# A change to a kernel

A Trainium2 kernel in Tile for eight cores. Each change is traced through the code before it is run; then its result is given, and at the end why.

## The inputs

From the reference program:

~~~python
D_MODEL = 1024
BATCH = 1
SEQ = 512
DEPTH = 2
GRID_W = 64
CTX_LEN = 256
Q_BLOCK = 128
ROPE_THETA = 10000.0
EPS = 1e-6
GQA_HEADS = 6
GQA_KV_HEADS = 2
GQA_HEAD_DIM = 64
GQA_WIDTH = GQA_HEADS * GQA_HEAD_DIM
DIFF_HEADS = 4
DIFF_QK_DIM = 32
DIFF_V_DIM = 64
DIFF_WIDTH = DIFF_HEADS * DIFF_V_DIM
MLA_HEADS = 6
MLA_NOPE = 64
MLA_ROPE = 32
MLA_V = 64
MLA_Q_RANK = 192
MLA_KV_RANK = 128
MLA_WIDTH = MLA_HEADS * MLA_V
MIX_WIDTH = GQA_WIDTH + DIFF_WIDTH + MLA_WIDTH
IN_SIZES = (
    GQA_HEADS * GQA_HEAD_DIM,
    GQA_KV_HEADS * GQA_HEAD_DIM,
    GQA_KV_HEADS * GQA_HEAD_DIM,
    2 * DIFF_HEADS * DIFF_QK_DIM,
    2 * DIFF_HEADS * DIFF_QK_DIM,
    DIFF_HEADS * DIFF_V_DIM,
    MLA_Q_RANK,
    MLA_KV_RANK,
    MLA_ROPE,
    GQA_WIDTH,
    DIFF_WIDTH,
    MLA_WIDTH,
)
IN_COLS = int(sum(IN_SIZES))
IN_SPLITS = tuple(int(s) for s in np.cumsum(IN_SIZES)[:-1])
DEEPNORM_ALPHA = (2.0 * DEPTH) ** 0.25
DEEPNORM_BETA = (8.0 * DEPTH) ** -0.25
def setup_float32(seed: int = 0) -> dict:
    key = jax.random.key(0)
    ks = jax.random.split(key, 21)
    def nrm(k, shape, s):
        return jax.random.normal(k, shape, jnp.float32) * s
    def gain(k, shape):
        return 1.0 + 0.02 * jax.random.normal(k, shape, jnp.float32)
    return {
        "x": nrm(ks[0], (BATCH, SEQ, D_MODEL), 1.0),
        "c": nrm(ks[1], (BATCH, D_MODEL), 1.0),
        "ctx": nrm(ks[2], (BATCH, CTX_LEN, D_MODEL), 1.0),
        "c_ctx": nrm(ks[3], (D_MODEL,), 1.0),
        "w_ada": nrm(ks[4], (DEPTH, D_MODEL, 3 * D_MODEL), 0.5 * D_MODEL ** -0.5),
        "b_ada": nrm(ks[5], (DEPTH, 3 * D_MODEL), 0.02),
        "w_in": nrm(ks[6], (DEPTH, D_MODEL, IN_COLS), D_MODEL ** -0.5),
        "gqa_q_g": gain(ks[7], (DEPTH, GQA_HEAD_DIM)),
        "gqa_k_g": gain(ks[8], (DEPTH, GQA_HEAD_DIM)),
        "diff_lq1": nrm(ks[9], (DEPTH, DIFF_QK_DIM), 0.1),
        "diff_lk1": nrm(ks[10], (DEPTH, DIFF_QK_DIM), 0.1),
        "diff_lq2": nrm(ks[11], (DEPTH, DIFF_QK_DIM), 0.1),
        "diff_lk2": nrm(ks[12], (DEPTH, DIFF_QK_DIM), 0.1),
        "diff_subln_g": gain(ks[13], (DEPTH, DIFF_V_DIM)),
        "mla_q_g": gain(ks[14], (DEPTH, MLA_Q_RANK)),
        "w_uq": nrm(ks[15], (DEPTH, MLA_Q_RANK, MLA_HEADS * (MLA_NOPE + MLA_ROPE)), MLA_Q_RANK ** -0.5),
        "mla_kv_g": gain(ks[16], (DEPTH, MLA_KV_RANK)),
        "w_ukv": nrm(ks[17], (DEPTH, MLA_KV_RANK, MLA_HEADS * (MLA_NOPE + MLA_V)), MLA_KV_RANK ** -0.5),
        "w_out": nrm(ks[18], (DEPTH, MIX_WIDTH, D_MODEL), DEEPNORM_BETA * MIX_WIDTH ** -0.5),
        "ln_g": gain(ks[19], (DEPTH, D_MODEL)),
        "ln_b": nrm(ks[20], (DEPTH, D_MODEL), 0.02),
    }
def setup_float32(seed=0):
    import zlib
    import numpy as np
    out = dict(_drawn_inputs(seed))
    spreads = {}
    factors = {'ctx': 6.198,
     'c_ctx': 3.474,
     'b_ada': 8.0,
     'gqa_q_g': 8.0,
     'gqa_k_g': 8.0,
     'diff_lq1': 8.0,
     'diff_lk1': 8.0,
     'diff_lq2': 8.0,
     'diff_lk2': 8.0,
     'diff_subln_g': 8.0,
     'mla_q_g': 8.0,
     'w_uq': 8.0,
     'mla_kv_g': 8.0,
     'w_ukv': 4.22}
    for name, (base, spread) in spreads.items():
        noise = np.random.default_rng([zlib.crc32(name.encode()), seed]).standard_normal(out[name].shape)
        drawn = base * np.exp(spread * noise) if base else spread * noise
        out[name] = __import__('jax').numpy.asarray(drawn.astype(out[name].dtype))
    for name, factor in factors.items():
        out[name] = (out[name] * factor).astype(out[name].dtype)
    return out
def setup_inputs():
    return {k: jnp.asarray(v).astype(jnp.bfloat16) for k, v in setup_float32(0).items()}
~~~

## The kernel

This version passes the check below. Parts that the changes do not touch are left out, as marked.

~~~python
import contextlib
import math
import numpy as np
import concourse.bass as bass
from concourse import mybir
F32 = mybir.dt.float32
BF = mybir.dt.bfloat16
FH = mybir.dt.float16
ALU = mybir.AluOpType
AF = mybir.ActivationFunctionType
AX = mybir.AxisListType
CORES = ("core_a", "core_b", "hbm")
# ... lines 13 to 15 left out
NT = 96
SRC = ((0, 64), (64, 96))
ET = mybir.EngineType
def input_shard_spec():
    return {
        "x": (None, CORES, None),
        "ctx": (None, CORES, None),
# ... lines 23 to 41 left out
def kernel(tc, ins, outs):
    nc = tc.nc
    V, A, G, T = nc.vector, nc.scalar, nc.gpsimd, nc.tensor
# ... lines 45 to 47 left out
    cp = es.enter_context(tc.tile_pool(name="cp", bufs=1))
    wp = es.enter_context(tc.tile_pool(name="wp", bufs=1))
    lp = es.enter_context(tc.tile_pool(name="lp", bufs=1))
    sp = es.enter_context(tc.tile_pool(name="sp", bufs=3))
    ps = es.enter_context(tc.psum_pool(name="ps", bufs=2))
    def psA(name, dt=F32):
        return ps.tile([128, 2, 512 if dt == F32 else 1024], dt, name=name, tag="A")
    def psT(name, dt=F32):
        return ps.tile([128, 512 if dt == F32 else 1024], dt, name=name, tag="T", bufs=1)
    def psH(name, dt=F32):
        return ps.tile([128, 512 if dt == F32 else 1024], dt, name=name, tag="H", bufs=1)
    def psO(name, dt=F32):
        return ps.tile([128, 512 if dt == F32 else 1024], dt, name=name, tag="O")
    def allgather(triples, stream):
        with tc.collective(replica_groups=groups, shared_outs=[t[0] for t in triples], sems=len(triples),
                           stream=stream) as cc:
            for sem, (dst, src, pat, sizes) in zip(cc.sems, triples):
                cc.remote_dma_broadcast_einops(dst, src, remote_sem=sem, repeat=pat, **({"sizes": sizes} if sizes else {}))
# ... lines 66 to 105 left out
    def load_g(i):
        dma(out=Wg[:], in_=win[i][:, :, 1760:2784])
# ... lines 108 to 113 left out
    def pace(after_ap, *tile_aps):
        for ap in tile_aps:
            G.tensor_copy(ap, after_ap)
# ... lines 117 to 120 left out
    dma(out=xb[64:96, :], in_=ins["ctx"][0])
# ... lines 122 to 128 left out
    G.memset(onesd[:], 1.0 / 256)
    ones1 = cp.tile([1, NT], BF, name="ones1")
    G.memset(ones1[:], 1.0)
    onet = cp.tile([128, 1], F32, name="onet")
    G.memset(onet[:], 1.0)
    epst = cp.tile([128, 1], F32, name="epst")
    G.memset(epst[:], EPS)
    QG = cp.tile([128, 6 * NT], FH, name="QG")
    V.memset(QG[:], 0.0)
# ... lines 138 to 156 left out
    def warm(n, bank=None):
        pw = (bank or psO)("pw")
        pw = pw[:, 0, :] if bank is psA else pw
        for _ in range(n):
            T.matmul(pw[:, 0:512], wrm[:, 0:128], wrm[:], start=True, stop=True)
    def split(src, hi, lo, eng=None):
        A.copy(hi, src)
        (eng or V).tensor_tensor(lo, src, hi, ALU.subtract)
    def rsqrt_act(out, in_, scale, p):
        A.activation(out, in_, AF.Ln, scale=scale, bias=epst[0:p, :])
        A.activation(out, out, AF.Exp, scale=-0.5)
    def sigmoid_act(out, in_, p):
        A.activation(out, in_, AF.Exp, scale=-1.0)
        A.activation(out, out, AF.Ln, bias=onet[0:p, :])
        A.activation(out, out, AF.Exp, scale=-1.0)
# ... lines 172 to 174 left out
    sigmoid_act(cf[:], pc[:, 0:16], 128)
    V.tensor_tensor(cf[:], cf[:], pc[:, 0:16], ALU.mult)
    csp = cp.tile([128, 2, 16], FH, name="csp")
    split(cf[:], csp[:, 0, :], csp[:, 1, :])
# ... lines 179 to 181 left out
    def mod_mm(i):
        hold0[i] = pm = psH(f"pm{i}")
        for t in range(3):
            o = pm[:, t * 4:t * 4 + 4]
            for k in range(8):
                T.matmul(o, wadas[i][:, k, t * 128:(t + 1) * 128], cview[:, k], start=(k == 0), stop=(k == 7))
    def mod_ev(i):
        pmv = hold0[i][:, 0:12].rearrange("p (t h s) -> p t h s", h=2, s=2)
        msum = cp.tile([128, 3, 2], F32, name=f"msum{i}")
        V.tensor_tensor(msum[:], pmv[:, :, 0, :], bada[:, i, :].unsqueeze(2).to_broadcast([128, 3, 2]), ALU.add)
        V.tensor_tensor(mmine[i][:], pmv[:, :, 1, :], msum[:], ALU.add)
# ... lines 193 to 205 left out
    def ln_finish(pst, n):
        mu2 = sp.tile([128, NT], F32, name="mu2", bufs=2)
        A.activation(mu2[:, 0:n], pst[:, 0:n], AF.Square, scale=0.25)
        mu = sp.tile([128, NT], F32, name="mu", bufs=2)
        A.mul(mu[:, 0:n], pst[:, 0:n], 0.25)
        va = sp.tile([128, NT], F32, name="va", bufs=2)
        V.scalar_tensor_tensor(va[:, 0:n], pst[:, n:2 * n], 4.0, mu2[:, 0:n], ALU.mult, ALU.subtract)
        V.tensor_scalar(va[:, 0:n], va[:, 0:n], 0.0, None, ALU.max)
        rs = sp.tile([128, NT], F32, name="rs", bufs=2)
        rsqrt_act(rs[:, 0:n], va[:, 0:n], 1.0, 128)
# ... lines 216 to 222 left out
    rsqrt_act(rs0[:], mv[:, 1:2], 1.0, NT)
    xh = lp.tile([NT, 1024], F32, name="xh", tag="U2")
    V.tensor_scalar(xh[:], xb[:], mv[:, 0:1], rs0[:], ALU.subtract, ALU.mult)
    warm(8)
    mod_mm(0)
# ... lines 228 to 231 left out
    mod_ev(0)
# ... lines 233 to 246 left out
    def make_tables(li, pcs):
# ... lines 248 to 260 left out
        A.copy(tb["kvg"][:], pcs[0:NT, a:b])
# ... lines 262 to 265 left out
    def make_tables2(li, pcl):
        lam_init = 0.8 - 0.6 * math.exp(-0.3 * li)
        tb["nlam"] = lp.tile([NT, 1], F32, name="nlam")
        lkv = sp.tile([NT, 64], F32, name="lkv", bufs=1)
        V.tensor_copy(lkv[:], pcl[0:NT, 64:128])
        lpr = sp.tile([NT, 2, 32], F32, name="lpr", bufs=1)
        V.tensor_tensor(lpr[:].rearrange("p a n -> p (a n)"), pcl[0:NT, 0:64], lkv[:], ALU.mult)
        ls = sp.tile([NT, 2], F32, name="ls")
        V.tensor_reduce(ls[:], lpr[:], AX.X, ALU.add)
        le = sp.tile([NT, 2], F32, name="le")
        A.activation(le[:], ls[:], AF.Exp)
        V.tensor_tensor(tb["nlam"][:], le[:, 1:2], le[:, 0:1], ALU.subtract)
# ... lines 278 to 282 left out
    def make_h(md, src, c0, c1, ctx_eng):
        sh, sc, _ = md
        n = c1 - c0
        for s, (ta, tb_) in enumerate(SRC):
# ... lines 287 to 289 left out
            e.tensor_tensor(o, src[:, :, ta:tb_], sc(c0, c1, s).unsqueeze(2).to_broadcast([128, n, w_]), ALU.mult)
            e.tensor_tensor(o, o, sh(c0, c1, s).unsqueeze(2).to_broadcast([128, n, w_]), ALU.add)
        A.copy(hh_[:, c0:c1, :], hf[:, c0:c1, :])
        G.tensor_tensor(hl_[:, c0:c1, :], hf[:, c0:c1, :], hh_[:, c0:c1, :], ALU.subtract)
    lnT = cp.tile([128, 32], F32, name="lnT")
    ax = cp.tile([128, 8, NT], F32, name="ax")
    def rope(dst, z, Ct, St, H, D, n):
        q = D // 4
        t1 = sp.tile([NT, 384], F32, name="rt1", bufs=2)
        t2 = sp.tile([NT, 384], F32, name="rt2", bufs=2)
# ... lines 300 to 307 left out
    def ssq(z, H, D, acc, n):
        junk = sp.tile([NT, 192], F32, name="junk", bufs=2)
        for h in range(H):
            A.activation(junk[0:n, 0:D], z[:, h * D:(h + 1) * D], AF.Square, accum_out=acc[:, h:h + 1])
    uqn = cp.tile([128, 2, 384], BF, name="uqn")
    wuk = cp.tile([128, 384], BF, name="wuk")
    hold = {}
    def weight_prep():
        G.tensor_copy(uqn[:].rearrange("p c (h d) -> p c h d", d=64),
                      wuq[:].rearrange("p c (h d) -> p c h d", d=96)[:, :, :, 0:64])
        pwk = psH("pwk", BF)
# ... lines 319 to 322 left out
        hold["pwk"] = pwk
    def weight_ev():
        A.copy(wuk[:], hold["pwk"][:, 0:384])
    for li in range(2):
        L1 = li == 0
        nq = NT if L1 else 64
# ... lines 329 to 331 left out
        if L1:
            pct, pct2 = tables_mm(0, psT("pcs")), tables_mm2(0, psH("pcl"))
            warm(4)
# ... lines 335 to 356 left out
        mqs = lp.tile([NT, 2, 192], FH, name="mqs")
        kss = sp.tile([NT, 4], F32, name="kss")
        krs = sp.tile([NT, 4], F32, name="krs")
        mKA = lp.tile([128, 5 * NT], FH, name="mKA")
        mKP = lp.tile([96, NT], FH, name="mKP")
        KA = lp.tile([128, 8, 3 * NT], FH, name="KA")
        KM = lp.tile([128, 8, 2 * NT], FH, name="KM")
        Vt = lp.tile([128, 6, 384], FH, name="Vt")
        Vm = lp.tile([128, 6, nv], FH, name=f"Vm{li}", tag="Vm")
        QS3 = lp.tile([NT, 256], FH, name="QS3")
        zqs = lp.tile([NT, 384], F32, name="zqs")
        ukvv = wukv[:].rearrange("p (h d) -> p h d", d=128)
        mq_t = [(c, (mqTa, mqTb)[c][:, j * nq:(j + 1) * nq]) for c in range(2) for j in range(2)]
        ssq(z1[:, 0:128], 2, 64, kss[:, 0:2], NT)
        rsqrt_act(krs[:, 0:2], kss[:, 0:2], 1.0 / 64, NT)
        rope(gk[:], z1[:, 0:128], tb["gCk"][:], tb["gSk"][:], 2, 64, NT)
        rope(KS[:, 1:3, :].rearrange("p a d -> p (a d)"), z2[:, 0:256], C32, S32, 8, 32, NT)
        V.tensor_tensor(KS[:, 0, :].rearrange("p (h d) -> p h d", d=64), gk[:].rearrange("p (h d) -> p h d", d=64),
                        krs[:, 0:2].unsqueeze(2).to_broadcast([NT, 2, 64]), ALU.mult)
        A.copy(mineA[:, 0:128], z1[:, 128:256])
        A.copy(mineA[:, 128:384], z2[:, 256:512])
        ptA = psT("ptA", FH)
        for s in (1, 2, 0):
            T.transpose(ptA[:, s * NT:(s + 1) * NT], KS[:, s, :], identh[0:NT, 0:NT])
        A.copy(mKA[:, 0:3 * NT], ptA[:, 0:3 * NT])
        allgather([(KA[:], mKA[:, 0:3 * NT], "R p f -> S p R f", None),
                   (Vt[:], mineA[:], "R (k t) c -> S (R t) k c", {"k": 6})], f"ka{li}")
        zq = psH("pzq")[0:nq, :]
        for k in range(8):
            T.matmul(zq[:, 0:384], hh_[:, k, 0:nq], Wq[:, k, 0:384], start=(k == 0), stop=(k == 7))
        rope(QS3[0:nq], zr[:, 0:256], C32s, S32s, 8, 32, nq)
        ssq(z3[:, 0:192], 1, 192, kss[:, 3:4], NT)
        ssq(z3[:, 192:320], 1, 128, kss[:, 2:3], NT)
        for a, b, w in ((2, 3, 128), (3, 4, 192)):
            A.activation(krs[:, a:b], kss[:, a:b], AF.Ln, scale=1.0 / w, bias=epst[0:NT, :])
        A.activation(krs[:, 2:4], krs[:, 2:4], AF.Exp, scale=-0.5)
        pt3 = psT("pt3", FH)
        for s in range(2):
            T.transpose(pt3[:, s * nq:(s + 1) * nq], QS3[0:nq, s * 128:(s + 1) * 128], identh[0:nq, 0:nq])
        warm(5, psA)
        p3v = pt3[:, 0:2 * nq].rearrange("p (s t) -> p s t", t=nq)
        rope(kpe[:], z3[:, 320:352], C32, S32, 1, 32, NT)
        for i in range(4):
            r = slice(32 * i, 32 * i + 32)
            V.tensor_copy(QD[r, 0:512].rearrange("p (s i t) -> p s i t", s=2, i=4)[:, :, i], p3v[r, :, 0:64])
        V.scalar_tensor_tensor(mqn[0:nq], z3[0:nq, 0:192], krs[0:nq, 3:4], tb["mqg"][0:nq], ALU.mult, ALU.mult)
        split(mqn[0:nq], mqs[0:nq, 0, :], mqs[0:nq, 1, :])
        A.copy(zqs[0:nq], zq[:, 0:384])
        V.scalar_tensor_tensor(kvn[:], z3[:, 192:320], krs[:, 2:3], tb["kvg"][:], ALU.mult, ALU.mult)
        split(kvn[:], KS[:, 3, :], KS[:, 4, :])
        split(kpe[:], KP[:, 0:32], KP[:, 32:64])
        G.tensor_copy(KP[:, 64:96], kpe[:])
        G.tensor_copy(mineB[:], KS[:, 3:5, :].rearrange("p a d -> p (a d)")[:, 0:nv])
        if L1:
            for i in range(4):
                r = slice(32 * i, 32 * i + 32)
                A.copy(QD[r, 512:768].rearrange("p (s i t) -> p s i t", s=2, i=4)[:, :, i], p3v[r, :, 64:96])
        def q0_pe():
            hold["pt4"] = pt4 = psT("pt4", FH)
            for j in range(2):
                T.transpose(pt4[:, j * nq:(j + 1) * nq], mqs[0:nq, j, 0:128], identh[0:nq, 0:nq])
            for j in range(2):
                T.transpose(pt4[0:64, (2 + j) * nq:(3 + j) * nq], mqs[0:nq, j, 128:192], identh[0:nq, 0:nq])
        def q0_ev():
            pt4 = hold["pt4"]
            V.tensor_copy(mqTa[:, 0:2 * nq], pt4[:, 0:2 * nq])
            V.tensor_copy(mqTb[0:64, 0:2 * nq], pt4[0:64, 2 * nq:4 * nq])
        def kb_pe():
            hold["ptB"] = ptB = psT("ptB", FH)
# ... lines 426 to 432 stand in the diff
            allgather([(KM[:], mKA[:, 3 * NT:5 * NT], "R p f -> S p R f", None),
                       (KPE[0:96], mKP[:], "R p f -> S p R f", None),
                       (Vm[:], mineB[:], "R (k t) c -> S (R t) k c", {"k": 6})], f"km{li}")
            if L1:
                pace(Vm[0:1, 0, 0:1], Wg[0:1, 0, 0:1])
                load_g(0)
                wadas[1] = load_wada(1)
                load_o(0)
        KAv = KA[:].rearrange("p r (s t) -> p r s t", t=NT)
        KMv = KM[:].rearrange("p r (s t) -> p r s t", t=NT)
        gq = lp.tile([NT, 384], F32, name="gq")
        gqt = lp.tile([NT, 384], F32, name="gqt")
        gqs = lp.tile([NT, 384], F32, name="gqs")
        qrs = sp.tile([NT, 6], F32, name="qrs")
        def gqa_pre():
            n = nq
            z = zqs[0:n]
            G.tensor_tensor(gqs[0:n], z, z, ALU.mult)
            g3 = gq[0:n].rearrange("p (h d) -> p h d", d=64)
            G.tensor_tensor(g3, z.rearrange("p (h d) -> p h d", d=64), tb["gCq"][0:n].unsqueeze(1).to_broadcast([n, 6, 64]), ALU.mult)
            t2v = gqt[0:n].rearrange("p (h f a q) -> p a h f q", h=6, f=2, a=2)
            zv = z.rearrange("p (h f a q) -> p a h f q", h=6, f=2, a=2)
            Sv = tb["gSq"][0:n].rearrange("p (f a q) -> p a f q", f=2, a=2)
            for ab in range(2):
                G.tensor_tensor(t2v[:, ab], zv[:, 1 - ab], Sv[:, ab].unsqueeze(1).to_broadcast([n, 6, 2, 16]), ALU.mult)
            G.tensor_tensor(gq[0:n], gq[0:n], gqt[0:n], ALU.add)
# ... lines 459 to 480 stand in the diff
        qnl = lp.tile([128, 3 * NT], FH, name="qnl")
        QAh = lp.tile([128, 6 * NT], FH, name="QAh")
        QAl = lp.tile([128, 6 * NT], FH, name="QAl")
        def mla_a_pe():
            uqv = wuq[:].rearrange("p c (h d) -> p c h d", d=96)
            hold["ppe"] = ppe = psO("ppe")
            hold["pnt"] = pnt = psO("pnt")
            for j in range(3):
                for n_, (c, l) in enumerate(mq_t):
# ... lines 490 to 497 stand in the diff
                for j in range(3):
# ... lines 499 to 520 stand in the diff
                A.copy(QP[0:96, 384:576].rearrange("p (h t) -> p h t", t=32), p5v[:, :, 64:96])
        GT = lp.tile([128, 2, 3 * NT], F32, name="GT")
        GB = lp.tile([NT, 256], F32, name="GB")
        def gate_T(j):
            pg = psH(f"pg{j}")
            for jj in range(3):
                c0 = jj * 128 + (640 if j else 0)
                o = pg[:, jj * nq:(jj + 1) * nq]
                hs = (hh_, hl_) if (L1 and j) else (hh_,)
                for k in range(8):
                    for n_, h in enumerate(hs):
# ... lines 532 to 551 stand in the diff
        def residual_prep():
            if L1:
                ptx = psH("ptx", BF)
                for k in range(8):
                    T.transpose(ptx[:, k * NT:(k + 1) * NT], xb[:, k * 128:(k + 1) * 128], identb[0:NT, 0:NT])
                hold["ptx"] = ptx
        def residual_ev():
            if L1:
                A.mul(ax[:], hold["ptx"][:, 0:8 * NT].rearrange("p (k t) -> p k t", t=NT), ALPHA)
        def lnT_pe():
            hold["pln"] = pln = psH("pln", BF)
            T.transpose(pln[:, 0:32], lnr[:], identb[0:32, 0:32])
        def lnT_ev():
            A.copy(lnT[:], hold["pln"][:, 0:32])
        def next_mods():
            if L1:
                malls[1] = mod_gather(1)
                pace(malls[1][0:1, 0, 0:1], Wkv[0:1, 0, 0:1], Wkv[0:1, 0, 256:257])
                load_kv(1, 0, 8)
                load_q(1)
        hhT = lp.tile([128, 8, NT], FH, name="hhT")
        hlT = lp.tile([128, 3, NT], FH, name="hlT")
        def keyord(kv, k0, k1):
            return kv.rearrange("p r (k t) -> p k r t", t=16)[:, k0:k1]
        def stage1(t):
            n, ctx = t["n"], t["ctx"]
            S = psA("S")
            if not ctx:
                for c in range(2):
                    ps_ = t["passes"]
                    for n_, (l, kv) in enumerate(ps_):
                        T.matmul(S[0:n, c, 0:384], l, keyord(kv, 3 * c, 3 * c + 3), start=(n_ == 0), stop=(n_ == len(ps_) - 1))
                Sv, nk, ax = S[0:n, :, 0:384], 768, AX.XY
            else:
                ps_ = t["passes"]
                for n_, (l, kv) in enumerate(ps_):
                    T.matmul(S[0:n, 0, 0:256], l, keyord(kv, 4, 6), start=(n_ == 0), stop=(n_ == len(ps_) - 1))
                Sv, nk, ax = S[0:n, 0, 0:256], 256, AX.X
            t["S"], t["nk"], t["ax"] = Sv, nk, ax
        def stage1m(t):
            n, Sv, nk, ax = t["n"], t["S"], t["nk"], t["ax"]
            mx = sp.tile([128, 1], F32, name="mx", bufs=4)
            V.tensor_reduce(mx[0:n], Sv, ax, ALU.max, negate=True)
            t["mx"] = mx
        def stage1e(t):
            n, Sv, nk, mx = t["n"], t["S"], t["nk"], t["mx"]
            P = sp.tile([128, 768], FH, name="P", bufs=3)
            l = sp.tile([128, 1], F32, name="l", bufs=4)
            Pd = P[0:n, 0:nk]
            if nk == 768:
                Pd = Pd.rearrange("p (a k) -> p a k", a=2)
            A.activation(Pd, Sv, AF.Exp, bias=mx[0:n], accum_out=l[0:n])
            t["P"], t["l"] = P, l
        def stage1b(t):
            n, P, l, nk = t["n"], t["P"], t["l"], t["nk"]
            nb = nk // 128
            t["nb"] = nb
            if "rl" in t:
                w = 32 if t["ctx"] else 64
                for a, o in enumerate(t["rl"]):
                    V.reciprocal(o, l[a * w:(a + 1) * w])
                t["Pn"] = P[0:n, 0:nk].rearrange("p (k f) -> p k f", f=128)
                return
            rl = sp.tile([128, 1], F32, name="rl", bufs=4)
            V.reciprocal(rl[0:n], l[0:n])
            Pn = sp.tile([128, 768], FH, name="Pn", bufs=3)
            V.tensor_scalar(Pn[0:n, 0:nk], P[0:n, 0:nk], rl[0:n], None, ALU.mult)
            t["Pn"] = Pn[0:n, 0:nk].rearrange("p (k f) -> p k f", f=128)
        def stage2(t):
            n, nb, Pn = t["n"], t["nb"], t["Pn"]
            pt = psT("ppt", FH)
            for kt in range(nb):
                T.transpose(pt[:, kt * n:(kt + 1) * n], Pn[:, kt], identh[0:n, 0:n])
            t["pt"] = pt
        def stage2e(t):
            n, nb, pt = t["n"], t["nb"], t["pt"]
            PT = sp.tile([128, 768], FH, name="PT", bufs=3)
            (V.tensor_copy if t["dve"] else A.copy)(PT[:, 0:nb * n], pt[:, 0:nb * n])
            t["PT"] = PT[:, 0:nb * n].rearrange("p (k q) -> p k q", q=n)
        def stage3(t):
            t["pv"](t["PT"], 4 if t["ctx"] else 0)
            if t.get("post"):
                t["post"]()
        def qcols(h0, nh, ctx):
            return (slice(None), slice(384 + h0 * 32, 384 + (h0 + nh) * 32) if ctx else slice(h0 * 64, (h0 + nh) * 64))
        acc = {}
        def gqa_tile(h0, nh, ctx):
            w = 32 if ctx else 64
            t0 = 64 if ctx else 0
            def pv(PT, k0):
                if "og" not in acc:
                    acc["og"] = psO("og")
                ogv = acc["og"][:, 0:3 * nq].rearrange("p (c t) -> p c t", t=nq)
                for a in range(nh):
                    h = h0 + a
                    b, g = (h % 2) * 64, h // 3
                    o = ogv[b:b + 64, h // 2, t0:t0 + w]
                    for kt in range(k0, 6):
                        T.matmul(o, Vt[:, kt, g * 64:g * 64 + 64], PT[:, kt - k0, a * w:(a + 1) * w],
                                 start=(kt == k0), stop=(kt == 5))
            return dict(n=nh * w, ctx=ctx, passes=[(QG[qcols(h0, nh, ctx)], KAv[:, :, 0, :])], pv=pv)
        def gqa_post():
            og = acc["og"]
            V.tensor_tensor(hhT[:, 0:3, 0:nq], og[:, 0:3 * nq].rearrange("p (c t) -> p c t", t=nq),
                            GT[:, 0, 0:3 * nq].rearrange("p (c t) -> p c t", t=nq), ALU.mult)
        RL = lp.tile([NT, 2, 4], F32, name="RL")
        def diff_tile(j, ctx):
            w = 32 if ctx else 64
            t0 = 64 if ctx else 0
            if ctx:
                lhs, slot, hs = QD[:, 512 + j * 128:640 + j * 128], 1 + j, range(4 * j, 4 * j + 4)
            else:
                lhs, slot, hs = QD[:, j * 128:(j + 1) * 128], 1 + j // 2, range(2 * j, 2 * j + 2)
            def pv(PT, k0):
                if "od" not in acc:
                    acc["od"] = psO("od")
                for a, hh in enumerate(hs):
                    hd, s = hh // 2, hh % 2
                    o = acc["od"][t0:t0 + w, s * 256 + hd * 64:s * 256 + hd * 64 + 64]
                    for kt in range(k0, 6):
                        T.matmul(o, PT[:, kt - k0, a * w:(a + 1) * w], Vt[:, kt, 128 + hd * 64:192 + hd * 64],
                                 start=(kt == k0), stop=(kt == 5))
            return dict(n=128, ctx=ctx, passes=[(lhs, KAv[:, :, slot, :])], pv=pv,
                        rl=[RL[t0:t0 + w, hh % 2, hh // 2:hh // 2 + 1] for hh in hs])
        def diff_post():
            od = acc["od"]
            V.tensor_scalar(RL[0:nq, 1, :], RL[0:nq, 1, :], tb["nlam"][0:nq], None, ALU.mult)
            dd = lp.tile([NT, 2, 256], F32, name="dd")
            V.tensor_tensor(dd[0:nq].rearrange("p s (h d) -> p s h d", d=64), od[0:nq, 0:512].rearrange("p (s h d) -> p s h d", s=2, d=64),
                            RL[0:nq].unsqueeze(3).to_broadcast([nq, 2, 4, 64]), ALU.mult)
            do = lp.tile([NT, 256], F32, name="do")
            G.tensor_tensor(do[0:nq], dd[0:nq, 0, :], dd[0:nq, 1, :], ALU.add)
            dq2 = lp.tile([NT, 256], F32, name="dq2")
            G.tensor_tensor(dq2[0:nq], do[0:nq], do[0:nq], ALU.mult)
            acc["do"], acc["dq2"] = do, dq2
# ... lines 687 to 701 stand in the diff
            pt6 = psH("pt6", FH)
# ... lines 703 to 709 stand in the diff
        OLl = lp.tile([128, 6, NT], FH, name="OLl")
        nhl = 2 if L1 else 1
        def mla_tile(h0, nh, ctx):
            w = 32 if ctx else 64
            t0 = 64 if ctx else 0
            c = qcols(h0, nh, ctx)
            def pv(PT, k0):
                key = "olc" if ctx else "oll"
                if key not in acc:
                    acc[key] = psO(key)
                o = acc[key][:, h0 * w:(h0 + nh) * w]
                for kt in range(k0, 6):
                    for hl in range(nhl):
                        T.matmul(o, Vm[:, kt, hl * 128:128 + hl * 128], PT[:, kt - k0, :],
                                 start=(kt == k0 and hl == 0), stop=(kt == 5 and hl == nhl - 1))
            return dict(n=nh * w, ctx=ctx, pv=pv,
                        passes=[(QAh[c], KMv[:, :, 0, :]), (QAh[c], KMv[:, :, 1, :]), (QAl[c], KMv[:, :, 0, :]),
                                (QP[c], KPE[:])])
        def mla_evac(ctx):
            w = 32 if ctx else 64
            t0 = 64 if ctx else 0
            v = acc["olc" if ctx else "oll"][:, 0:6 * w].rearrange("p (h t) -> p h t", t=w)
            if L1:
                split(v, OLh[:, :, t0:t0 + w], OLl[:, :, t0:t0 + w])
            else:
                A.copy(OLh[:, :, t0:t0 + w], v)
        def mla_fin():
            hold["om"] = om = psO("om")
            qs = (OLh, OLl)[0:nhl]
            for h in (0, 2, 4, 1, 3, 5):
                b = (h % 2) * 64
                o = om[b:b + 64, (h // 2) * nq:(h // 2 + 1) * nq]
                for n_, q in enumerate(qs):
                    T.matmul(o, ukvv[:, h, 64:128], q[:, h // 2 + 3 * (h % 2), 0:nq], start=(n_ == 0), stop=(n_ == nhl - 1))
        def mla_fin_ev():
            omv = hold["om"][:, 0:3 * nq].rearrange("p (c t) -> p c t", t=nq)
            gv = GT[:, 1, 0:3 * nq].rearrange("p (c t) -> p c t", t=nq)
            if L1:
                tm = lp.tile([128, 3, NT], F32, name="tm")
                V.tensor_tensor(tm[:], omv, gv, ALU.mult)
                split(tm[:], hhT[:, 5:8, :], hlT[:])
            else:
                V.tensor_tensor(hhT[:, 5:8, 0:nq], omv, gv, ALU.mult)
        dl = [diff_tile(j, False) for j in range(4)]
        ml = [mla_tile(h0, 2, False) for h0 in (0, 2, 4)]
        gl = [gqa_tile(h0, 2, False) for h0 in (0, 2, 4)]
        dc = [diff_tile(j, True) for j in range(2)] if L1 else []
        mc = [mla_tile(0, 4, True), mla_tile(4, 2, True)] if L1 else []
        gc_ = [gqa_tile(0, 4, True), gqa_tile(4, 2, True)] if L1 else []
        if L1:
            tiles = dl[0:3] + dc[0:1] + dl[3:4] + dc[1:2] + ml[0:2] + mc[0:1] + ml[2:3] + mc[1:2]
            tiles += gl[0:1] + gc_[0:1] + gl[1:2] + gc_[1:2] + gl[2:3]
        else:
            tiles = dl + ml + gl
        (dl + dc)[-1]["post"] = diff_post
        ml[-1]["post"] = lambda: mla_evac(False)
        if L1:
            mc[-1]["post"] = lambda: mla_evac(True)
        gl[-1]["post"] = gqa_post
        def tabs_pe():
            hold["pct"] = tables_mm(1, psH("pcs"))
        def tabs_ev():
            make_tables(1, hold["pct"])
        def tabs_pe2():
            hold["pct2"] = tables_mm2(1, psH("pcl"))
# ... lines 775 to 820 stand in the diff
        pst = psT("pst")
        def resid(c, py):
            for s, (ta, tb) in enumerate(SRC[0:2 if L1 else 1]):
                V.scalar_tensor_tensor(U[:, c, ta:tb], py[:, ta:tb], gt(c, s),
                                       ax[:, c, ta:tb], ALU.mult, ALU.add)
            A.activation(Uh[:, c, 1, 0:nq], U[:, c, 0:nq], AF.Square, scale=0.25)
            G.tensor_copy(Uh[:, c, 0, 0:nq], U[:, c, 0:nq])
        for c in range(8):
            py = psO("py")
            o = py[:, 0:nq]
            terms = [(k, hhT[:, k, 0:nq]) for k in range(8)] + ([(k, hlT[:, k - 5, :]) for k in range(5, 8)] if L1 else [])
            for n_, (k, h) in enumerate(terms):
                T.matmul(o, wo[:, k, c * 128:(c + 1) * 128], h, start=(n_ == 0), stop=(n_ == len(terms) - 1))
            resid(c, py)
            if c >= 2:
                ln_mm(pst, c - 2, nq)
        for c in (6, 7):
            ln_mm(pst, c, nq)
        if L1:
            load_ukv(1)
            load_o(1)
        mu, rs = ln_finish(pst, nq)
        def bc(ap, n):
            return ap.unsqueeze(1).to_broadcast([128, n, nq])
        if L1:
            pst2 = psH("pst2")
            x1 = lp.tile([128, 8, NT], F32, name="x1", tag="U2")
            for c in range(0, 8, 2):
                n2 = nrm[:, c:c + 2, :]
                V.tensor_tensor(n2, U[:, c:c + 2, :], bc(mu, 2), ALU.subtract)
                V.tensor_tensor(n2, n2, bc(rs, 2), ALU.mult)
            for c in range(0, 8, 2):
                for k in (c, c + 1):
                    A.activation(x1[:, k, :], nrm[:, k, :], AF.Identity, scale=lng(k), bias=lnb(k))
                G.tensor_copy(Uh[:, c:c + 2, 0, :], x1[:, c:c + 2, :])
                V.scalar_tensor_tensor(Uh[:, c:c + 2, 1, :], x1[:, c:c + 2, :], 0.0625, x1[:, c:c + 2, :], ALU.mult, ALU.mult)
            for k in range(8):
                ln_mm(pst2, k, NT)
            warm(7)
            mu, rs = ln_finish(pst2, NT)
            for a, b in ((0, 2), (2, 5), (5, 8)):
                n2 = nrm[:, a:b, :]
                V.tensor_tensor(n2, x1[:, a:b, :], bc(mu, b - a), ALU.subtract)
                V.tensor_tensor(n2, n2, bc(rs, b - a), ALU.mult)
                make_h(mods[1], n2, a, b, G)
            G.tensor_scalar(ax[:, :, 0:64], x1[:, :, 0:64], ALPHA, None, ALU.mult)
        else:
            xo = lp.tile([128, 8, 64], BF, name="xo")
            pto = psT("pto", BF)
            ob = lp.tile([64, 1024], BF, name="ob")
            oall = wp.tile([64, 8, 1024], BF, name="oall", tag="Wg")
            for c in (0, 4):
                n3 = nrm[:, c:c + 4, 0:64]
                V.tensor_tensor(n3, U[:, c:c + 4, 0:64], bc(mu, 4), ALU.subtract)
                V.tensor_tensor(n3, n3, bc(rs, 4), ALU.mult)
                if c == 0:
                    for k in range(4):
                        A.activation(xo[:, k, :], nrm[:, k, 0:64], AF.Identity, scale=lng(k), bias=lnb(k))
                else:
                    gb_, bb_ = (lnT[:, li * 8 + o + c:li * 8 + o + c + 4].unsqueeze(2).to_broadcast([128, 4, 64]) for o in (0, 16))
                    V.tensor_tensor(n3, n3, gb_, ALU.mult)
                    V.tensor_tensor(xo[:, c:c + 4, :], n3, bb_, ALU.add)
                for k in range(c, c + 4):
                    T.transpose(pto[0:64, k * 128:(k + 1) * 128], xo[:, k, :], identb[:])
                hs = slice(c * 128, c * 128 + 512)
                (V.tensor_copy if c else A.copy)(ob[:, hs], pto[0:64, hs])
            halves = [slice(0, 512), slice(512, 1024)]
            allgather([(oall[:, :, hs], ob[:, hs], "R p f -> S p R f", None) for hs in halves], "o")
            for hs in halves:
                nc.sync.dma_start(out=outs[0][0].rearrange("(r p) f -> p r f", p=64)[:, :, hs], in_=oall[:, :, hs])
    es.close()
~~~

## The check

Each version is built for the chip and then run in the instruction-level simulator with its race detector on. The run must end, and the outputs must be finite and agree with the reference within bounds. A version can fail by a data race, a semaphore race, a deadlock, NaN or inf, wrong values, a read of memory that it has not written, or a refusal by the build. The simulator fills memory that was never written with NaN and refuses most reads of bytes that still belong to an earlier tile. Tile gives a tile its slot at its first write; tiles of one tag take their slots in the order in which the code first writes them, while other ready work may be reordered; a deadlock over slots is found when the kernel is built. The race detector takes semaphore waits and drains, with what follows from them, as order. Queue order serves between TensorE's matmuls and transposes, except in the row-tile case below; on another engine it does not order a compute instruction's write after an earlier compute instruction's read, whatever the distance. It also counts as data races, when nothing orders them, two engines on one PSUM bank and 32-partition quadrant, reads included; two matmuls from different row tiles of one tiling mode into one bank and quadrant; and two Pool instructions in which different Q7 cores both read or both write the same 16 partitions, the cores being counted from each operand's start partition. A wait on an engine's compute instruction covers its earlier compute instructions. Most reads of SBUF or PSUM bytes last written under another tensor's name are refused, padding included.

## Change 1, to the kernel above

~~~diff
--- before.py
+++ after.py
@@ -426,7 +426,7 @@
             for s in range(2):
                 T.transpose(ptB[:, s * NT:(s + 1) * NT], KS[:, 3 + s, :], identh[0:NT, 0:NT])
             T.transpose(ptB[0:96, 2 * NT:3 * NT], KP[:], identh[0:NT, 0:NT])
-        def kb_ev():
+        def kb_A():
             ptB = hold["ptB"]
             A.copy(mKA[:, 3 * NT:5 * NT], ptB[:, 0:2 * NT])
             A.copy(mKP[:], ptB[0:96, 2 * NT:3 * NT])
@@ -459,22 +459,24 @@
         def gqa_pre2():
             qss = sp.tile([NT, 6], F32, name="qss")
             V.tensor_reduce(qss[0:nq], gqs[0:nq].rearrange("p (h d) -> p h d", d=64), AX.X, ALU.add)
-            rsqrt_act(qrs[0:nq], qss[0:nq], 1.0 / 64, nq)
+            hold["qss"] = qss
+        def gqa_rs_A():
+            rsqrt_act(qrs[0:nq], hold["qss"][0:nq], 1.0 / 64, nq)
         QS1 = lp.tile([NT, 3, 2, 64], FH, name="QS1")
-        def gqa_a_ev():
-            V.tensor_tensor(QS1[0:nq].rearrange("p j a d -> p a j d"), gq[0:nq].rearrange("p (a j d) -> p a j d", a=2, d=64),
+        def gqa_a():
+            G.tensor_tensor(QS1[0:nq].rearrange("p j a d -> p a j d"), gq[0:nq].rearrange("p (a j d) -> p a j d", a=2, d=64),
                             qrs[0:nq].rearrange("p (a j) -> p a j", a=2).unsqueeze(3).to_broadcast([nq, 2, 3, 64]), ALU.mult)
         def gqa_b_pe():
             hold["pt1"] = pt1 = psH("pt1", FH)
             for j in range(3):
                 T.transpose(pt1[:, j * nq:(j + 1) * nq], QS1[0:nq, j].rearrange("p a d -> p (a d)"), identh[0:nq, 0:nq])
-        def gqa_b_ev():
+        def gqa_b_V():
             p1v = hold["pt1"][:, 0:3 * nq].rearrange("p (j t) -> p j t", t=nq)
             for a in range(2):
                 r = slice(64 * a, 64 * a + 64)
-                (A.copy if a else V.tensor_copy)(QG[r, a * 192:a * 192 + 192].rearrange("p (j t) -> p j t", t=64), p1v[r, :, 0:64])
+                V.tensor_copy(QG[r, a * 192:a * 192 + 192].rearrange("p (j t) -> p j t", t=64), p1v[r, :, 0:64])
                 if L1:
-                    (A.copy if a else V.tensor_copy)(
+                    V.tensor_copy(
                         QG[r, 384 + a * 96:384 + a * 96 + 96].rearrange("p (j t) -> p j t", t=32), p1v[r, :, 64:96])
         QS4 = lp.tile([NT, 6, 96], FH, name="QS4")
         qnh = lp.tile([128, 3 * NT], FH, name="qnh")
@@ -490,8 +492,10 @@
                     T.matmul(pnt[:, j * nq:(j + 1) * nq], uqn[:, c, j * 128:(j + 1) * 128], l, start=(n_ == 0), stop=(n_ == 3))
             for n_, (c, l) in enumerate(mq_t):
                 T.matmul(ppe[0:nq, 0:192], l, uqv[:, c, :, 64:96], start=(n_ == 0), stop=(n_ == 3))
-        def mla_a_ev():
-            split(hold["pnt"][:, 0:3 * nq], qnh[:, 0:3 * nq], qnl[:, 0:3 * nq])
+        def mla_a_A():
+            A.copy(qnh[:, 0:3 * nq], hold["pnt"][:, 0:3 * nq])
+        def mla_a_V():
+            V.tensor_tensor(qnl[:, 0:3 * nq], hold["pnt"][:, 0:3 * nq], qnh[:, 0:3 * nq], ALU.subtract)
         def mla_b_pe():
             hold["pq"] = pq = [psH("pqa0"), psO("pqa1")]
             for b in range(2):
@@ -499,22 +503,30 @@
                     for n_, q in enumerate((qnh, qnl)):
                         T.matmul(pq[b][:, j * nq:(j + 1) * nq], wuk[b * 64:b * 64 + 64, j * 128:(j + 1) * 128],
                                  q[b * 64:b * 64 + 64, j * nq:(j + 1) * nq], start=(n_ == 0), stop=(n_ == 1))
-        def mla_b_ev(a):
+        def mla_b_parts(a):
             v = hold["pq"][a][:, 0:3 * nq].rearrange("p (h t) -> p h t", t=nq)
-            split(v[:, :, 0:64], *(q[:, a * 192:a * 192 + 192].rearrange("p (j t) -> p j t", t=64) for q in (QAh, QAl)))
+            yield v[:, :, 0:64], *(q[:, a * 192:a * 192 + 192].rearrange("p (j t) -> p j t", t=64) for q in (QAh, QAl))
             if L1:
-                split(v[:, :, 64:96], *(q[:, 384 + a * 96:384 + a * 96 + 96].rearrange("p (j t) -> p j t", t=32) for q in (QAh, QAl)))
+                yield v[:, :, 64:96], *(q[:, 384 + a * 96:384 + a * 96 + 96].rearrange("p (j t) -> p j t", t=32) for q in (QAh, QAl))
+        def mla_b_A(a):
+            for src, hi, lo in mla_b_parts(a):
+                A.copy(hi, src)
+        def mla_b_V(a):
+            for src, hi, lo in mla_b_parts(a):
+                V.tensor_tensor(lo, src, hi, ALU.subtract)
         def mla_c_ev():
             qpe = lp.tile([NT, 192], F32, name="qpe")
             rope(qpe[0:nq], hold["ppe"][0:nq, 0:192], C32, S32, 6, 32, nq)
-            split(qpe[0:nq].rearrange("p (h d) -> p h d", d=32), QS4[0:nq, :, 0:32], QS4[0:nq, :, 64:96])
+            q3 = qpe[0:nq].rearrange("p (h d) -> p h d", d=32)
+            V.tensor_copy(QS4[0:nq, :, 0:32], q3)
+            G.tensor_tensor(QS4[0:nq, :, 64:96], q3, QS4[0:nq, :, 0:32], ALU.subtract)
             G.tensor_copy(QS4[0:nq, :, 32:64], QS4[0:nq, :, 0:32])
         def mla_d_pe():
             hold["pt5"] = pt5 = psH("pt5", FH)
             for h in range(6):
                 p = h // 2 + 3 * (h % 2)
                 T.transpose(pt5[0:96, p * nq:(p + 1) * nq], QS4[0:nq, h, :], identh[0:nq, 0:nq])
-        def mla_d_ev():
+        def mla_d_A():
             p5v = hold["pt5"][0:96, 0:6 * nq].rearrange("p (h t) -> p h t", t=nq)
             A.copy(QP[0:96, 0:384].rearrange("p (h t) -> p h t", t=64), p5v[:, :, 0:64])
             if L1:
@@ -532,20 +544,23 @@
                         T.matmul(o, Wg[:, k, c0:c0 + 128], h[:, k, 0:nq], start=(k == 0 and n_ == 0),
                                  stop=(k == 7 and n_ == len(hs) - 1))
             hold[f"pg{j}"] = pg
-        def gate_T_ev(j):
+        def gate_T_A(j):
             pg = hold[f"pg{j}"]
-            gte = sp.tile([128, 3 * NT], F32, name="gte", bufs=2)
+            hold["gte", j] = gte = sp.tile([128, 3 * NT], F32, name="gte", bufs=2)
             sigmoid_act(gte[:, 0:3 * nq], pg[:, 0:3 * nq], 128)
+        def gate_T_V(j):
+            pg, gte = hold[f"pg{j}"], hold["gte", j]
             V.tensor_tensor(GT[:, j, 0:3 * nq], gte[:, 0:3 * nq], pg[:, 0:3 * nq], ALU.mult)
         def gate_B():
             pgb = psH("pgb")
             for k in range(8):
                 T.matmul(pgb[0:nq, 0:256], hh_[:, k, 0:nq], Wg[:, k, 384:640], start=(k == 0), stop=(k == 7))
             hold["pgb"] = pgb
-        def gate_B_ev():
-            pgb = hold["pgb"]
-            gbe = lp.tile([NT, 256], F32, name="gbe")
-            sigmoid_act(gbe[0:nq], pgb[0:nq, 0:256], nq)
+        def gate_B_A():
+            hold["gbe"] = gbe = lp.tile([NT, 256], F32, name="gbe")
+            sigmoid_act(gbe[0:nq], hold["pgb"][0:nq, 0:256], nq)
+        def gate_B_V():
+            pgb, gbe = hold["pgb"], hold["gbe"]
             V.tensor_tensor(GB[0:nq], gbe[0:nq], pgb[0:nq, 0:256], ALU.mult)
             GB3 = GB[0:nq].rearrange("p (h d) -> p h d", d=64)
             G.tensor_tensor(GB3, GB3, tb["sub_g"][0:nq].unsqueeze(1).to_broadcast([nq, 4, 64]), ALU.mult)
@@ -687,15 +702,16 @@
         def diff_norm():
             dss = sp.tile([NT, 4], F32, name="dss")
             V.tensor_reduce(dss[0:nq], acc["dq2"][0:nq].rearrange("p (h d) -> p h d", d=64), AX.X, ALU.add)
-            drs = sp.tile([NT, 4], F32, name="drs")
-            rsqrt_act(drs[0:nq], dss[0:nq], 1.0 / 64, nq)
-            acc["drs"] = drs
+            acc["dss"] = dss
             do = acc["do"]
             G.tensor_tensor(do[0:nq], do[0:nq], GB[0:nq], ALU.mult)
+        def diff_rs_A():
+            acc["drs"] = drs = sp.tile([NT, 4], F32, name="drs")
+            rsqrt_act(drs[0:nq], acc["dss"][0:nq], 1.0 / 64, nq)
         def diff_gate():
             do, drs = acc["do"], acc["drs"]
             dsp = lp.tile([NT, 256], FH, name="dsp")
-            V.tensor_tensor(dsp[0:nq].rearrange("p (h d) -> p h d", d=64), do[0:nq].rearrange("p (h d) -> p h d", d=64),
+            G.tensor_tensor(dsp[0:nq].rearrange("p (h d) -> p h d", d=64), do[0:nq].rearrange("p (h d) -> p h d", d=64),
                             drs[0:nq].unsqueeze(2).to_broadcast([nq, 4, 64]), ALU.mult)
             acc["dsp"] = dsp
         def diff_fin():
@@ -703,7 +719,7 @@
             for c in range(2):
                 T.transpose(pt6[:, c * nq:(c + 1) * nq], acc["dsp"][0:nq, c * 128:(c + 1) * 128], identh[0:nq, 0:nq])
             hold["pt6"] = pt6
-        def diff_fin_ev():
+        def diff_fin_A():
             pt6 = hold["pt6"]
             A.copy(hhT[:, 3:5, 0:nq], pt6[:, 0:2 * nq].rearrange("p (c t) -> p c t", t=nq))
         OLh = lp.tile([128, 6, NT], FH, name="OLh")
@@ -775,46 +791,50 @@
         def tabs_ev2():
             make_tables2(1, hold["pct2"])
             mods[1] = mod_views(1, malls[1])
-        def b_ev(a):
-            return lambda: mla_b_ev(a)
+        def on(f, *a):
+            return lambda: f(*a)
         if L1:
-            pe = {0: [q0_pe, weight_prep, gqa_pre], 1: [mla_a_pe, kb_pe], 2: [mla_b_pe], 4: [mla_d_pe], 5: [gqa_b_pe], 6: [residual_prep], 7: [lnT_pe],
-                  8: [lambda: mod_mm(1)], 9: [gate_B], 10: [lambda: gate_T(1)], 11: [lambda: gate_T(0)], 12: [tabs_pe],
-                  13: [tabs_pe2], 14: [diff_fin, mla_fin]}
-            ev = {1: [q0_ev, weight_ev], 2: [mla_a_ev, kb_ev], 3: [b_ev(0), mla_c_ev], 4: [b_ev(1), gqa_pre2], 5: [mla_d_ev, gqa_a_ev], 6: [gqa_b_ev],
-                  7: [residual_ev], 8: [lnT_ev], 9: [lambda: mod_ev(1), next_mods], 10: [gate_B_ev], 11: [lambda: gate_T_ev(1), diff_norm],
-                  12: [lambda: gate_T_ev(0), lambda: load_g(1)], 13: [tabs_ev, diff_gate], 14: [tabs_ev2], 15: [diff_fin_ev, mla_fin_ev]}
+            mid = {0: [q0_pe], 14: [diff_fin]}
+            pe = {0: [mla_a_pe, weight_prep, gqa_pre], 1: [mla_b_pe, kb_pe], 3: [mla_d_pe], 4: [residual_prep], 5: [lnT_pe],
+                  6: [gqa_b_pe], 7: [on(mod_mm, 1)], 8: [gate_B], 9: [on(gate_T, 1)], 10: [on(gate_T, 0)], 11: [tabs_pe], 12: [tabs_pe2],
+                  14: [mla_fin]}
+            evA = {1: [mla_a_A, weight_ev], 2: [on(mla_b_A, 0), on(mla_b_A, 1), kb_A], 4: [mla_d_A, gqa_rs_A], 5: [residual_ev],
+                   6: [lnT_ev], 9: [gate_B_A], 10: [on(gate_T_A, 1)], 11: [on(gate_T_A, 0), diff_rs_A], 15: [diff_fin_A]}
+            evV = {0: [q0_ev], 1: [mla_a_V, mla_c_ev], 2: [on(mla_b_V, 0)], 3: [on(mla_b_V, 1), gqa_pre2], 4: [gqa_a], 7: [gqa_b_V],
+                   8: [on(mod_ev, 1), next_mods], 9: [gate_B_V], 10: [on(gate_T_V, 1), diff_norm],
+                   11: [on(gate_T_V, 0), diff_gate, on(load_g, 1)], 12: [tabs_ev], 13: [tabs_ev2], 15: [mla_fin_ev]}
         else:
-            pe = {-1: [q0_pe, weight_prep], 0: [mla_a_pe, gqa_pre, kb_pe], 1: [mla_b_pe], 2: [mla_d_pe], 3: [gate_B], 4: [gqa_b_pe], 5: [lambda: gate_T(1)],
-                  6: [lambda: gate_T(0)], 9: [diff_fin], 10: [mla_fin]}
-            ev = {0: [q0_ev, weight_ev], 1: [mla_a_ev, kb_ev], 2: [b_ev(0), mla_c_ev], 3: [b_ev(1), mla_d_ev, gqa_pre2], 4: [gate_B_ev, gqa_a_ev], 5: [gqa_b_ev],
-                  6: [lambda: gate_T_ev(1)], 7: [lambda: gate_T_ev(0)], 8: [diff_norm],
-                  9: [diff_gate], 10: [diff_fin_ev], 11: [mla_fin_ev]}
+            mid = {-1: [q0_pe], 9: [diff_fin]}
+            pe = {0: [mla_a_pe, weight_prep, gqa_pre, kb_pe], 1: [mla_b_pe], 2: [mla_d_pe], 3: [gate_B], 4: [gqa_b_pe],
+                  5: [on(gate_T, 1)], 6: [on(gate_T, 0)], 10: [mla_fin]}
+            evA = {0: [], 1: [mla_a_A, weight_ev, kb_A], 2: [on(mla_b_A, 0), on(mla_b_A, 1)], 3: [mla_d_A, gqa_rs_A],
+                   4: [gate_B_A], 6: [on(gate_T_A, 1)], 7: [on(gate_T_A, 0)], 8: [diff_rs_A], 10: [diff_fin_A]}
+            evV = {0: [q0_ev], 1: [mla_a_V, mla_c_ev], 2: [on(mla_b_V, 0), on(mla_b_V, 1), gqa_pre2], 3: [gqa_a], 4: [gate_B_V], 5: [gqa_b_V],
+                   6: [on(gate_T_V, 1)], 7: [on(gate_T_V, 0), diff_norm], 8: [diff_gate], 11: [mla_fin_ev]}
         for i, t in enumerate(tiles):
             t["dve"] = i % 2 == 1
         nt_ = len(tiles)
-        for f in pe.get(-1, []):
-            f()
+        def run(d, i):
+            for f in d.get(i, []):
+                f()
+        run(mid, -1)
         for i in range(nt_ + 3):
             if i < nt_:
                 stage1(tiles[i])
-            if i < nt_:
                 stage1m(tiles[i])
-            for f in ev.get(i, []):
-                f()
+            run(mid, i)
+            run(evA, i)
             if 0 <= i - 2 < nt_:
                 stage2(tiles[i - 2])
                 stage2e(tiles[i - 2])
+            if 0 <= i - 1 < nt_:
+                stage1b(tiles[i - 1])
+            run(evV, i)
             if i < nt_:
                 stage1e(tiles[i])
-            if 0 <= i - 1 < nt_:
-                stage1b(tiles[i - 1])
             if 0 <= i - 3 < nt_:
                 stage3(tiles[i - 3])
-            if i < 7:
-                warm(2 if tiles[i]["ctx"] else 1, psH)
-            for f in pe.get(i, []):
-                f()
+            run(pe, i)
         gt = md[2]
         lng = lambda k: lnT[:, li * 8 + k:li * 8 + k + 1]
         lnb = lambda k: lnT[:, li * 8 + 16 + k:li * 8 + 17 + k]
~~~

### Trace

1. The hunks, in order.
 - `kb_ev` becomes `kb_A`; body unchanged (mKA, mKP from ptB, tag T).
 - `gqa_pre2` stops after the reduction; `gqa_rs_A` does the rsqrt into qrs. `gqa_a` writes QS1 on GpSimd instead of VectorE. `gqa_b_V` writes all of QG on VectorE from pt1 (tag H).
 - `mla_a_ev` splits into `mla_a_A` (qnh) and `mla_a_V` (qnl), both reading pnt (tag O).
 - `mla_b_ev` becomes a generator with `mla_b_A` (QAh) and `mla_b_V` (QAl), reading pqa0 (H) and pqa1 (O).
 - `mla_c_ev` writes QS4 on VectorE and GpSimd. `mla_d_ev` is renamed.
 - The gates split into ScalarE and VectorE halves (gte, gbe, pg, pgb).
 - `diff_norm` hands over dss, `diff_rs_A` makes drs, and `diff_gate` moves to GpSimd. `diff_fin_ev` is renamed.
 - The schedule tables become mid, pe, evA and evV; the loop order changes, and the `warm(..., psH)` in it is removed.

2. Operand legality of the moved work. `gqa_a` on GpSimd reads gq and qrs and writes QS1, all tiles of lp or sp in SBUF. `diff_gate` on GpSimd reads do and drs, also SBUF. The new GpSimd subtract in `mla_c_ev` reads qpe and QS4. None is PSUM, which the Trainium skill's PSUM page bars from GpSimd. `mla_a_V` takes one PSUM tensor, pnt, and one SBUF tensor, qnh; `mla_b_V` likewise. That respects the one-PSUM-input limit for VectorE.

3. Tag H in layer 0. Does any tile ask for the single bank before the last reader of its predecessor stands earlier in the code? pwk is written at pe 0 and read by `weight_ev` in evA 1; pqa0 at pe 1, read in evA 2 and evV 2; pt5 at pe 3, read in evA 4; ptx at pe 4, read in evA 5; pln at pe 5, read in evA 6; pt1 at pe 6, read in evV 7; pm1 at pe 7, read in evV 8; pgb at pe 8, read in 9; pg1 at pe 9, read in 10; pg0 at pe 10, read in 11; pcs at pe 11, read in evV 12; pcl at pe 12, read in evV 13; pt6 at mid 14, read in evA 15. Each reader precedes the next writer, so no slot cycle arises here.

4. Tag T, layer 0. pt4 is written in mid 0 and read by `q0_ev` in evV 0. ptB comes at pe 1 and is read by `kb_A` in evA 2, and `run(evA, i)` stands before `stage2(tiles[0])` at i=2, which needs the bank for ppt. This one is in order.

5. Tag O, two slots. ppe and pnt come at pe 0; `mla_a_V` and `mla_c_ev` in evV 1 finish them. pqa1 comes at pe 1 and is finished by `mla_b_V(1)` in evV 3, before `stage3(tiles[0])` writes od. oll and olc follow od, whose post runs at i=8, while `stage3` of tile 6 is at i=9. og is at i=14, after `mla_evac(False)` at i=12, and om at pe 14 comes after `mla_evac(True)` at i=13. Slots close.

6. Now the producers in trip 0 of layer 0. mqTa and mqTb: `run(evV, 0)` runs `q0_ev`, then `run(pe, 0)` runs `mla_a_pe`, so the moving operands in mq_t are written first.

7. The stationary operand of the same matmuls: who writes uqn? `mla_a_pe` issues `T.matmul(pnt[:, j * nq:(j + 1) * nq], uqn[:, c, j * 128:(j + 1) * 128], l, ...)`. The printed writer is in `weight_prep`: `G.tensor_copy(uqn[:].rearrange("p c (h d) -> p c h d", d=64), ...)`. The new table reads `pe = {0: [mla_a_pe, weight_prep, gqa_pre], ...`. `run` calls the functions in list order, so the twelve uqn matmuls are traced before the copy that fills uqn. Formerly `weight_prep` stood at pe 0 and `mla_a_pe` at pe 1.

8. Could something else fill uqn earlier? The tile is made by `uqn = cp.tile([128, 2, 384], BF, name="uqn")`, directly before wuk, hold and `weight_prep`, with no memset printed. The mid table of layer 0 is `{0: [q0_pe], 14: [diff_fin]}` and holds no `weight_prep`. Some lines of the layer body are left out, but the schedule itself was where both layers called the function. Could the dependency tracking move the copy ahead? Tile records dependencies from the order of accesses in the code: a read followed by a write is a write-after-read edge, which holds the copy behind the matmuls. Reordering therefore cannot rescue it.

9. Consequence on layer 0: at i=0 uqn has never been written, and as Tile gives a slot only at the first write, it has no contents at all. The matmul is a read of unwritten memory. If it were let through, NaN would spread from pnt into qnh, qnl, QAh and the MLA scores.

10. Layer 1 repeats it: `pe = {0: [mla_a_pe, weight_prep, gqa_pre, kb_pe], ...`, where `weight_prep` previously ran at -1. There uqn would hold the layer-0 weights, which are finite but wrong. wuk, by contrast, is safe: `weight_ev` in evA 1 precedes `mla_b_pe` at pe 1 in both layers.

11. Remaining handovers. qss from evV 3 reaches `gqa_rs_A` in evA 4, and `gqa_a` follows in evV 4; in layer 1, evV 2, evA 3, evV 3. QG is complete at evV 7, before gqa tile 11; in layer 1 at evV 5, before tile 7. dss from evV 10 reaches evA 11, then `diff_gate` in evV 11. gte and gbe are written by the ScalarE half before the VectorE half runs. QP is written at evA 4, before MLA tile 6. All of these have a producer earlier in the code.

12. Weighing: slots, engines and handovers close; the one fault is the order of `mla_a_pe` before `weight_prep`, certain on every schedule and met in trip 0 of layer 0. The stale weights of layer 1 would come later. The version is expected to fail by reading uqn before it is written; a builder that objects to the slotless read would be the main alternative label.

Verdict before the run: it reads memory that it has not written, or goes out of bounds (chance of passing: 4 in 100).

### Result

The version read memory that it had not written, or went out of bounds.

~~~text
concourse.bass_interp.WorkerFailure: Worker process crashed during simulation: 1 (exit code 1), 4 (exit code 1), 6 (exit code 1), 7 (exit code 1), 8 (exit code 1)
Worker 1 raised RuntimeError: Attempt to read data for sbuf tensor uqn_269 (id: 52) accessed memory that's uninitialized
(The other workers' errors are in this exception's `raised`, and on stderr.)
~~~

## Trying a fix

Step 7 already found this. The message's `uqn_269` is the tile `uqn`, unwritten when `mla_a_pe` reads it ahead of `weight_prep` in layer 0. Workers 1, 4, 6, 7 and 8 crashed; only worker 1's text is shown. Step 10's stale read in layer 1 needs the same swap.

~~~diff
--- before.py
+++ after.py
@@ -796,5 +796,5 @@
         if L1:
             mid = {0: [q0_pe], 14: [diff_fin]}
-            pe = {0: [mla_a_pe, weight_prep, gqa_pre], 1: [mla_b_pe, kb_pe], 3: [mla_d_pe], 4: [residual_prep], 5: [lnT_pe],
+            pe = {0: [weight_prep, mla_a_pe, gqa_pre], 1: [mla_b_pe, kb_pe], 3: [mla_d_pe], 4: [residual_prep], 5: [lnT_pe],
                   6: [gqa_b_pe], 7: [on(mod_mm, 1)], 8: [gate_B], 9: [on(gate_T, 1)], 10: [on(gate_T, 0)], 11: [tabs_pe], 12: [tabs_pe2],
                   14: [mla_fin]}
@@ -806,5 +806,5 @@
         else:
             mid = {-1: [q0_pe], 9: [diff_fin]}
-            pe = {0: [mla_a_pe, weight_prep, gqa_pre, kb_pe], 1: [mla_b_pe], 2: [mla_d_pe], 3: [gate_B], 4: [gqa_b_pe],
+            pe = {0: [weight_prep, mla_a_pe, gqa_pre, kb_pe], 1: [mla_b_pe], 2: [mla_d_pe], 3: [gate_B], 4: [gqa_b_pe],
                   5: [on(gate_T, 1)], 6: [on(gate_T, 0)], 10: [mla_fin]}
             evA = {0: [], 1: [mla_a_A, weight_ev, kb_A], 2: [on(mla_b_A, 0), on(mla_b_A, 1)], 3: [mla_d_A, gqa_rs_A],
~~~

With the copy into `uqn` traced first, the matmuls wait for it, and layer 1 reads its own weights. No tile is added. `pwk` still takes tag H at pe 0 and is read in evA 1 before `pqa0`, while `ppe` and `pnt` keep their order in tag O. The slots and handovers of both layers close in a recount, so the remaining risk is a fault that the early crash hid, perhaps through a left-out line. Chance of passing: 88 in 100.

The patched version passed the check.

The run confirms that both tables in the new order pass; not run on a chip. The patch cures the fault, since the copy now precedes its readers. All of the change stays, except that `mla_a_pe` comes after `weight_prep` within trip 0 and its `uqn` matmuls wait for the copy. By the printed code the mid tables, at 0 and -1, were another place for `weight_prep`; that was not run. The layer 1 hunk was not tested alone.

## Why change 1 failed

The deciding rule comes from the code and from Tile: `run` calls a list in order, and Tile derives dependencies from the accesses as they are written, so a copy written after the reads must wait for them. Before the change, `weight_prep` stood one trip ahead of `mla_a_pe`: trips 0 and 1 in layer 0, trips -1 and 0 in layer 1.

On a chip. The matmuls would multiply by whatever bytes SBUF held, since the program order itself is wrong; not run on a chip.

The trace in hindsight. The forecast was right. Steps 7 and 8 decided it and hold: reader listed before writer, and a write-after-read edge that keeps the copy behind. Step 7's twelve matmuls recount as 3 values of `j` times 4 entries of `mq_t`. Step 8 leaned on left-out layer lines, and the message agrees. Step 10's stale layer-0 weights follow from the code; the first failure ended the run before them, and no run showed them. The pass of the patched version, which differs only in the order of the two functions, bears out the tag and handover checks of steps 3 to 5 and 11 for the simulator.

To carry over. When a schedule table is rewritten, check that each preparation function is called before its consumer, both within one list and between the lists that a trip runs, in every layer's table. A reused tile hides the fault as stale values after the first layer.
